# Evacuation of the second gate/up accumulator banks in the fast-product pair of the feed-forward layer

A Trainium2 kernel in Tile, reviewed for correctness before it was run.

## The reference

~~~python
import jax, jax.numpy as jnp
from jax import lax
import numpy as np
D_MODEL = 1024
BATCH = 1
SEQ = 512
DEPTH = 2
CHUNK = 64
Q_BLOCK = 128
D_MIX = D_MODEL
N_HEADS = 8
QK_NOPE = 64
QK_ROPE = 32
QK_DIM = QK_NOPE + QK_ROPE
V_DIM = 64
Q_LORA = 384
KV_LORA = 256
ATTN_W = N_HEADS * V_DIM
CONV_W = D_MIX - ATTN_W
CONV_K = 31
D_FF = 2816
ROPE_THETA = 10000.0
EPS = 1e-6
IN_COLS = Q_LORA + KV_LORA + QK_ROPE + 2 * CONV_W
kernel_name = "hymba_mla_conformer_conv_macaron"
def rms_norm(x, g):
    xf = x.astype(jnp.float32)
    y = xf * lax.rsqrt(jnp.mean(xf * xf, axis=-1, keepdims=True) + EPS)
    return (y * g.astype(jnp.float32)).astype(x.dtype)
def layer_norm(x, g, b):
    xf = x.astype(jnp.float32)
    mu = jnp.mean(xf, axis=-1, keepdims=True)
    xc = xf - mu
    y = xc * lax.rsqrt(jnp.mean(xc * xc, axis=-1, keepdims=True) + EPS)
    return (y * g.astype(jnp.float32) + b.astype(jnp.float32)).astype(x.dtype)
def swiglu(x, w_gate, w_up, w_down):
    return (jax.nn.silu(x @ w_gate) * (x @ w_up)) @ w_down
def rope_tables(seq_len):
    pos = jnp.arange(seq_len, dtype=jnp.float32)
    inv_freq = 1.0 / (ROPE_THETA ** (jnp.arange(0, QK_ROPE, 2, dtype=jnp.float32) / QK_ROPE))
    ang = pos[:, None] * inv_freq[None, :]
    return jnp.cos(ang), jnp.sin(ang)
def apply_rope(x, cos, sin):
    xf = x.astype(jnp.float32)
    half = QK_ROPE // 2
    x1, x2 = xf[..., :half], xf[..., half:]
    c, s = cos[None, :, None, :], sin[None, :, None, :]
    out = jnp.concatenate([x1 * c - x2 * s, x1 * s + x2 * c], axis=-1)
    return out.astype(x.dtype)
def chunk_causal_attention(q, k, v):
    b, h, s, _ = q.shape
    scale = QK_DIM ** -0.5
    outs = []
    for i in range(s // Q_BLOCK):
        q0 = i * Q_BLOCK
        k_end = q0 + Q_BLOCK
        qs = q[:, :, q0:k_end]
        ks = k[:, :, :k_end]
        vs = v[:, :, :k_end]
        scores = jnp.einsum('bhqd,bhkd->bhqk', qs, ks).astype(jnp.float32) * scale
        q_chunk = (q0 + jnp.arange(Q_BLOCK)) // CHUNK
        k_chunk = jnp.arange(k_end) // CHUNK
        allowed = k_chunk[None, :] <= q_chunk[:, None]
        scores = jnp.where(allowed[None, None], scores, -1e30)
        probs = jax.nn.softmax(scores, axis=-1).astype(vs.dtype)
        outs.append(jnp.einsum('bhqk,bhkd->bqhd', probs, vs))
    out = jnp.concatenate(outs, axis=1)
    return out.reshape(b, s, h * V_DIM)
def mla_group(c_q_raw, c_kv_raw, k_pe_raw, q_lat_g, w_uq, kv_lat_g, w_ukv, q_g, k_g, cos, sin):
    b, s, _ = c_q_raw.shape
    q = (rms_norm(c_q_raw, q_lat_g) @ w_uq).reshape(b, s, N_HEADS, QK_DIM)
    kv = (rms_norm(c_kv_raw, kv_lat_g) @ w_ukv).reshape(b, s, N_HEADS, QK_NOPE + V_DIM)
    k_nope, v = kv[..., :QK_NOPE], kv[..., QK_NOPE:]
    k_pe = jnp.broadcast_to(k_pe_raw[:, :, None, :], (b, s, N_HEADS, QK_ROPE))
    k = jnp.concatenate([k_nope, k_pe], axis=-1)
    q = rms_norm(q, q_g)
    k = rms_norm(k, k_g)
    q = jnp.concatenate([q[..., :QK_NOPE], apply_rope(q[..., QK_NOPE:], cos, sin)], axis=-1)
    k = jnp.concatenate([k[..., :QK_NOPE], apply_rope(k[..., QK_NOPE:], cos, sin)], axis=-1)
    q = jnp.transpose(q, (0, 2, 1, 3))
    k = jnp.transpose(k, (0, 2, 1, 3))
    v = jnp.transpose(v, (0, 2, 1, 3))
    return chunk_causal_attention(q, k, v)
def conv_group(u_raw, conv_w, conv_b, ln_g, ln_b):
    a, g = u_raw[..., :CONV_W], u_raw[..., CONV_W:]
    u = a * jax.nn.sigmoid(g)
    y = lax.conv_general_dilated(
        u, conv_w[:, None, :].astype(u.dtype),
        window_strides=(1,), padding=[(CONV_K - 1, 0)],
        dimension_numbers=('NWC', 'WIO', 'NWC'),
        feature_group_count=CONV_W)
    y = y + conv_b
    return jax.nn.silu(layer_norm(y, ln_g, ln_b))
def setup_inputs(seed: int = 0) -> dict:
    key = jax.random.key(seed)
    ks = jax.random.split(key, 24)
    L, D, F = DEPTH, D_MODEL, D_FF
    def w(k, shape, fan_in):
        return jax.random.normal(k, shape, jnp.float32) * (fan_in ** -0.5)
    def gain(k, shape):
        return 1.0 + 0.02 * jax.random.normal(k, shape, jnp.float32)
    def bias(k, shape):
        return 0.02 * jax.random.normal(k, shape, jnp.float32)
    return {
        "x": jax.random.normal(ks[0], (BATCH, SEQ, D), jnp.float32),
        "ffn1_norm": gain(ks[1], (L, D)),
        "ffn1_w_gate": w(ks[2], (L, D, F), D),
        "ffn1_w_up": w(ks[3], (L, D, F), D),
        "ffn1_w_down": w(ks[4], (L, F, D), F),
        "mix_norm": gain(ks[5], (L, D)),
        "w_in": w(ks[6], (L, D, IN_COLS), D),
        "q_latent_norm": gain(ks[7], (L, Q_LORA)),
        "w_uq": w(ks[8], (L, Q_LORA, N_HEADS * QK_DIM), Q_LORA),
        "kv_latent_norm": gain(ks[9], (L, KV_LORA)),
        "w_ukv": w(ks[10], (L, KV_LORA, N_HEADS * (QK_NOPE + V_DIM)), KV_LORA),
        "q_norm": gain(ks[11], (L, QK_DIM)),
        "k_norm": gain(ks[12], (L, QK_DIM)),
        "conv_w": w(ks[13], (L, CONV_K, CONV_W), CONV_K),
        "conv_b": bias(ks[14], (L, CONV_W)),
        "conv_ln_g": gain(ks[15], (L, CONV_W)),
        "conv_ln_b": bias(ks[16], (L, CONV_W)),
        "w_out": w(ks[17], (L, D_MIX, D), D_MIX),
        "ffn2_norm": gain(ks[18], (L, D)),
        "ffn2_w_gate": w(ks[19], (L, D, F), D),
        "ffn2_w_up": w(ks[20], (L, D, F), D),
        "ffn2_w_down": w(ks[21], (L, F, D), F),
        "post_norm": gain(ks[22], (L, D)),
    }
def reference(x, ffn1_norm, ffn1_w_gate, ffn1_w_up, ffn1_w_down, mix_norm, w_in,
              q_latent_norm, w_uq, kv_latent_norm, w_ukv, q_norm, k_norm,
              conv_w, conv_b, conv_ln_g, conv_ln_b, w_out,
              ffn2_norm, ffn2_w_gate, ffn2_w_up, ffn2_w_down, post_norm):
    cos, sin = rope_tables(x.shape[1])
    o_kv = Q_LORA
    o_pe = Q_LORA + KV_LORA
    o_cv = Q_LORA + KV_LORA + QK_ROPE
    for l in range(DEPTH):
        x = x + 0.5 * swiglu(rms_norm(x, ffn1_norm[l]), ffn1_w_gate[l], ffn1_w_up[l], ffn1_w_down[l])
        h = rms_norm(x, mix_norm[l])
        p = h @ w_in[l]
        attn = mla_group(p[..., :o_kv], p[..., o_kv:o_pe], p[..., o_pe:o_cv],
                         q_latent_norm[l], w_uq[l], kv_latent_norm[l], w_ukv[l],
                         q_norm[l], k_norm[l], cos, sin)
        conv = conv_group(p[..., o_cv:], conv_w[l], conv_b[l], conv_ln_g[l], conv_ln_b[l])
        x = x + jnp.concatenate([attn, conv], axis=-1) @ w_out[l]
        x = x + 0.5 * swiglu(rms_norm(x, ffn2_norm[l]), ffn2_w_gate[l], ffn2_w_up[l], ffn2_w_down[l])
        x = rms_norm(x, post_norm[l])
    return x
_drawn_inputs = setup_inputs
def setup_inputs(seed=0):
    import zlib
    import numpy as np
    out = dict(_drawn_inputs(seed))
    spreads = {}
    factors = {'ffn1_norm': 4.232,
     'mix_norm': 4.034,
     'q_latent_norm': 8.0,
     'kv_latent_norm': 8.0,
     'q_norm': 8.0,
     'k_norm': 8.0,
     'conv_ln_g': 4.113,
     'conv_ln_b': 4.689,
     'ffn2_norm': 5.259}
    for name, (base, spread) in spreads.items():
        noise = np.random.default_rng([zlib.crc32(name.encode()), seed]).standard_normal(out[name].shape)
        drawn = base * np.exp(spread * noise) if base else spread * noise
        out[name] = __import__('jax').numpy.asarray(drawn.astype(out[name].dtype))
    for name, factor in factors.items():
        out[name] = (out[name] * factor).astype(out[name].dtype)
    return out
~~~

## The kernel before

This version passed the check below.

Parts that the change does not touch are left out, as marked.

~~~python
from contextlib import ExitStack, nullcontext
import concourse.bass as bass
import concourse.tile as tile
from concourse import mybir
from concourse._compat import with_exitstack
FP = mybir.dt.float32
FR = mybir.dt.float32r
BF = mybir.dt.bfloat16
I32 = mybir.dt.int32
AF = mybir.ActivationFunctionType
ALU = mybir.AluOpType
AX = mybir.AxisListType
P = 128
D = 1024
S = 512
L = 2
KD = D // P
NT = S // P
H = 8
DN = 64
DR = 32
DQ = DN + DR
DV = 64
QL = 384
KVL = 256
CW = 512
CK = 31
F = 2816
NF = F // P
EPS = 1e-6
WC = 1024
HS = S // 2
RING = 35
WIDE = 6
NP = 3
NC = 2
CHUNKS = ((0, 2), (2, 5), (5, 8), (8, 11))
CONV = "DAAD"
AHEAD = 2
PAUSE = 16
SEQ = "q0 R c1 q1 q2 qo k kt tt uq uk c2 c3"
POOLW = "wo"
QFOLD = 0
GLUP = 0
EARLY = "s"
PRELOAD = 1
E1 = 0
YP = 1
E2 = 2
E3 = 3
WOG = 3
WAKE = 10
KS = (0, 2, 4, 6, 1, 3, 5, 7)
WOP = 4
EVP = "DAD"
ORDER = "t0s1p3v4o5"
JOINED = ("b21", "t3", "t4")
VECS = [("g1", 8), ("gm", 8), ("g2", 8), ("gp", 8), ("gql", 3), ("gkl", 2),
        ("cw", 4 * CK), ("cb", 4), ("lg", 4), ("lb", 4), ("gq", 1), ("gk", 1)]
VOFF = {}
# ... lines 61 to 64 left out
VN = _o
CCOS, CSIN, CID = 0, 64, 128
CN = 256
@with_exitstack
def encoder_kernel(ctx: ExitStack, tc: tile.TileContext, xT, consts, vecs, rgain, wgu1, wd1, wdq1,
                   wcv, wql, wkl, wuq, wkv, wout, wgu2, wd2, wdq2, out):
    nc = tc.nc
    PSUM = bass.MemoryType.PSUM
    cpool = ctx.enter_context(tc.tile_pool(name="const", bufs=1))
    ring = ctx.enter_context(tc.tile_pool(name="ring", bufs=RING))
    tmps = ctx.enter_context(tc.tile_pool(name="tmps", bufs=5))
    wpool = ctx.enter_context(tc.tile_pool(name="w", bufs=4))
    small = ctx.enter_context(tc.tile_pool(name="small", bufs=2))
    psum = ctx.enter_context(tc.tile_pool(name="psum", bufs=7, space=PSUM))
# ... lines 79 to 82 left out
    def slot(dt=FP, w=S):
        return ring.tile([P, w], dt, tag="r", name=nm("r"))
    def tmp(w=S, dt=FP):
        return tmps.tile([P, w], dt, tag="t", name=nm("t"))
    def bank():
        return psum.tile([P, S], FP, tag="ps", name=nm("ps"))
    def tiny(tag, w, dt=FP):
        return small.tile([P, w], dt, tag=tag, name=nm(tag))
    V, A, G, T = nc.vector, nc.scalar, nc.gpsimd, nc.tensor
    x = cpool.tile([P, KD, S], FP, name="x")
    cst = cpool.tile([P, CN], FP, name="cst")
    vec = cpool.tile([P, L, VN], FP, name="vec")
    rg = cpool.tile([P, L, 2, DR], FP, name="rg")
    first_gain = cpool.tile([P, KD], FP, name="first_gain")
# ... lines 97 to 99 left out
    ones = cpool.tile([P, P], FP, name="ones")
# ... lines 101 to 105 left out
    minus_half = cpool.tile([P, H], FP, name="minus_half")
    V.memset(minus_half, -0.5)
    onesm = cpool.tile([P, P], FP, name="onesm")
    V.memset(onesm, 1.0 / CW)
    mrow = cpool.tile([P, P], BF, name="mrow")
    V.memset(mrow, 0.0)
    V.memset(mrow[0:1, 0:64], 1.0)
    mneg = cpool.tile([P, 64], BF, name="mneg")
# ... lines 114 to 118 left out
    def load_w(src, w, kind=""):
        raw = wpool.tile([P, WC], FP, tag="raw", name=nm("raw"), bufs=3)
        nc.sync.dma_start(out=raw[:, :w], in_=src)
        hi = wpool.tile([P, WC], FR, tag="wh", name=nm("wh"))
        order["cast"] = A.copy(hi[:, :w], raw[:, :w]).ins
        lo = low()
        if kind == "sum":
# ... lines 126 to 128 left out
        (G if kind in POOLW.split() else V).tensor_tensor(lo[:, :w], raw[:, :w], hi[:, :w].bitcast(FP),
                                                          ALU.subtract)
        return hi, lo
    def low():
        return wpool.tile([P, WC], FR, tag="wl", name=nm("wl"))
    order = {}
    def mm3(o, lh, ll, rh, rl, first, last, free=False):
        T.matmul(o, lh, rh, start=first, stop=False, skip_group_check=free)
        T.matmul(o, lh, rl, start=False, stop=False, skip_group_check=free)
        order["mm"] = T.matmul(o, ll, rh, start=False, stop=last, skip_group_check=free).ins
        return order["mm"]
    def split(src, made=slot):
        hi, lo = made(FR), made(FR)
        order["high"] = A.copy(hi, src).ins
        order["evicted"] = V.tensor_tensor(lo, src, hi.bitcast(FP), ALU.subtract).ins
        return hi, lo
    def split_scaled(src, scale, w=S, p=P):
        hi, lo = slot(FR, w), slot(FR, w)
        order["split"] = A.activation(hi[:p], src, AF.Copy, scale=scale).ins
        V.scalar_tensor_tensor(lo[:p], src, scale, hi[:p].bitcast(FP), ALU.mult, ALU.subtract)
        return hi, lo
    def rsqrt(y, ve):
        return G.tensor_tensor(y, ve, minus_half[:, 0:y.shape[1]], ALU.pow).ins
    class Stats:
        def __init__(self):
            self.acc = self.tail = None
        def add(self, src, scale=1.0, last=False, eng=None, apart=False):
            if self.acc is None:
                self.acc = slot()
                A.activation(self.acc, src, AF.Square, scale=scale)
                return
            sq = tmp()
            A.activation(sq, src, AF.Square, scale=scale)
            if apart:
# ... lines 163 to 165 left out
        def sums(self):
            ps = bank()
            parts = [self.acc] + ([self.tail] if self.tail is not None else [])
            for part in parts:
                for t in range(NT):
                    order["sums"] = T.matmul(ps[:, t:t + 1], part[:, t * P:(t + 1) * P], ones[:, 0:1],
                                             start=part is self.acc and (t == 0 or len(parts) == 1),
                                             stop=part is parts[-1], skip_group_check=len(parts) > 1).ins
            return ps[:, 0:NT]
        def token(self, n):
            self.ve = small.tile([P, NT], FP, tag="vtok", name=nm("vtok"), bufs=4)
            V.tensor_scalar(self.ve, self.sums(), 1.0 / n, EPS, ALU.mult, ALU.add)
            r = small.tile([P, NT], FP, tag="rtok", name=nm("rtok"), bufs=4)
            rsqrt(r, self.ve)
            return r
    def spread(r):
        dg = tmp()
        V.tensor_tensor(dg.rearrange("p (t j) -> p t j", t=NT),
                        ident[:, None, :].to_broadcast([P, NT, P]),
                        r[:, :, None].to_broadcast([P, NT, P]), ALU.mult)
        ps = bank()
        order["spread"] = T.matmul(ps, ones, dg, start=True, stop=True).ins
        return ps
    def spread_sb(r):
        ps = spread(r)
        R = slot()
        A.copy(R, ps)
        return R
    def group(o, w, rhs, ks, n, ts=slice(0, S)):
# ... lines 195 to 197 left out
    def groups(srcs, rhs, ws=None):
        ws = ws or [load_w(src, WC) for src in srcs]
        os = [bank() for _ in srcs]
        for ks in (range(KD - 1), range(KD - 1, KD)):
            for o, w in zip(os, ws):
                group(o, w, rhs, ks, KD)
        return os
    def split_into(q, src, w=WC):
        hi = wpool.tile([P, WC], FR, tag="wh", name=nm("wh"))
        A.copy(hi[:, :w], src[:, :w])
        lo = low()
        order["lo"] = V.tensor_tensor(lo[:, :w], src[:, :w], hi[:, :w].bitcast(FP), ALU.subtract).ins
        return hi, lo
    def ffn(l, gx, norm, wgu, wd, wdq, gain, done, w0=None, halved=KD):
        with tc.tile_pool(name="f", bufs=4) as fpool:
            ffn_body(fpool, l, gx, norm, wgu, wd, wdq, gain, done, w0, halved)
    def ffn_body(fpool, l, gx, norm, wgu, wd, wdq, gain, done, w0, halved):
        def quarter():
            return fpool.tile([P, WC], FP, tag="fr", name=nm("fr"), bufs=4)
        def late():
            return wpool.tile([P, WC], FP, tag="raw", name=nm("raw"), bufs=3)
        def wide(t):
            return t.rearrange("p (j t) -> p j t", j=2)
        def quarters(w, n, first=False):
            a = quarter(), quarter() if first else late(), quarter(), quarter()
            for q in range(4):
                nc.sync.dma_start(out=a[q][:, :n], in_=w[q])
# ... lines 225 to 232 left out
            for k in KS:
                for gu, o in enumerate(os):
                    w = ws[k % 2]
                    c = slice(gu * 512 + k // 2 * P, gu * 512 + (k // 2 + 1) * P)
                    mm3(o, w[0][:, c], w[1][:, c], gx[k][0], gx[k][1], k == KS[0], k == KS[-1])
        def plain_out(os, R):
            t = tmp()
            V.tensor_tensor(t, os[0], R, ALU.mult)
            s = tmp()
            A.activation(s, t, AF.Silu)
            u = tmp()
            V.tensor_tensor(u, os[1], R, ALU.mult)
            V.tensor_tensor(u, u, s, ALU.mult)
            return split(u)
        def after(name):
            return tc.issue_after(order[name]) if name in order else nullcontext()
        X = {n: [] for n in ("b11", "b21", "b22", "t1", "t2", "t3", "t4")}
        def operands(R):
            def joined(src):
                both = fpool.tile([P, 2, S], FR, tag="xj", name=nm("xj"), bufs=WIDE)
                A.copy(both[:, :, 0:HS], src)
                V.tensor_tensor(both[:, :, HS:S], src, both[:, :, 0:HS].bitcast(FP), ALU.subtract)
                return both
            def halved(src, own=False):
                hi, lo = (fpool.tile([P, S], FR, tag="xs", name=nm("xs"), bufs=2) if own else slot(FR)
                          for _ in range(2))
                h3, l3 = (v.rearrange("p (j t) -> p j t", j=2) for v in (hi, lo))
                A.copy(h3, src)
                V.tensor_tensor(l3, src, h3.bitcast(FP), ALU.subtract)
                return hi, lo
            def diff(a, b, op=ALU.subtract):
                t = tmp().rearrange("p (j t) -> p j t", j=2)
                V.tensor_tensor(t, a, b, op)
                return t
            for i in range(2):
                e, o = wide(quarter()), wide(quarter())
                for j in range(2):
                    for par, t in ((0, e), (1, o)):
                        m = 4 * i + 2 * j + par
                        V.scalar_tensor_tensor(t[:, j], x[:, m, :], gain[:, m:m + 1], R, ALU.mult, ALU.mult)
                        yield
                b11, b12, b21, b22 = (v[:, :, h * HS:(h + 1) * HS] for v in (e, o) for h in range(2))
                for n, src in (("b11", b11), ("b21", b21)):
                    X[n].append((joined if n in JOINED else halved)(src))
                    yield
                t3 = diff(b12, b22)
                yield
                t2 = diff(t3, b11)
                yield
                X["t2"].append((joined if "t2" in JOINED else halved)(t2))
                yield
                X["t3"].append((joined if "t3" in JOINED else halved)(t3))
                yield
                t1 = diff(b11, b12)
                yield
                X["t1"].append((joined if "t1" in JOINED else halved)(t1))
                yield
                t4 = diff(b21, t2, ALU.add)
                yield
                X["t4"].append((joined if "t4" in JOINED else halved)(t4))
                yield
                X["b22"].append(halved(b22, i == 1))
                yield
        def product(o, w, n, start, stop):
            with tc.issue_after(order["pe"]):
                for gu in range(2):
                    for k in range(4):
                        hi, lo = X[n][k // 2]
                        t = slice(k % 2 * HS, (k % 2 + 1) * HS)
                        c = slice(gu * 512 + k * P, gu * 512 + (k + 1) * P)
                        last = mm3(o[:, gu * HS:(gu + 1) * HS], w[0][:, c], w[1][:, c], hi[:, t], lo[:, t],
                                   start and gu == 0 and k == 0, stop and k == 3, True)
            order["pe"] = last
        def product_joined(os, w, n, start):
            with tc.issue_after(order["pe"]):
                for gu, o in enumerate(os):
                    for k in range(4):
                        both = X[n][k // 2][:, k % 2]
                        c = slice(gu * 512 + k * P, gu * 512 + (k + 1) * P)
                        T.matmul(o, w[0][:, c], both, start=start and k == 0, stop=False, skip_group_check=True)
                        last = T.matmul(o[:, 0:HS], w[1][:, c], both[:, 0:HS], start=False, stop=k == 3,
                                        skip_group_check=True).ins
            order["pe"] = last
        def parts(os):
            return [(slice(gu * HS, (gu + 1) * HS), o[:, 0:HS], o[:, HS:S]) for gu, o in enumerate(os)]
        def copied(o, src):
            A.copy(o, src)
            return o
        def subtracted(w, src, n=WC):
            lo = fpool.tile([P, WC], FR, tag="ls", name=nm("ls"), bufs=2)
            A.activation(lo[:, :n], src[:, :n], AF.Copy, scale=-1.0)
            G.dma_start(out=lo[:, :n], in_=w, accum_op=ALU.add)
            return lo
        def summed(w, src, n=WC, lo=None):
            lo = subtracted(w, src, n) if lo is None else lo
            hi = wpool.tile([P, WC], FR, tag="wh", name=nm("wh"))
            A.copy(hi[:, :n], src[:, :n])
            return hi, lo
        def pair(p, quartered):
            a11, a12, a21, a22, s3 = quarters(wgu[l, p], WC, p == CHUNKS[0][1])
            bx, by, bz = bank(), (bank(), bank()), (bank(), bank())
            product(bx, split_into("a11", a11), "b11", True, True)
            a = copied(tmp(), bx)
            product_joined(by, summed(wgu[l, p, 1], a12), "b21", True)
            with after("first"):
                V.tensor_tensor(s3, a11, a21, ALU.add)
                V.tensor_tensor(a21, a21, a22, ALU.add)
                V.tensor_tensor(a11, a11, a21, ALU.add)
                V.tensor_tensor(a12, a12, a11, ALU.add)
            s = tmp()
            for c, main, rest in parts(by):
                V.tensor_tensor(a[:, c], a[:, c], main, ALU.add)
                V.tensor_tensor(a[:, c], a[:, c], rest, ALU.add)
                if c.start == 0:
                    A.activation(s[:, 0:HS], a[:, 0:HS], AF.Silu)
            V.tensor_tensor(s[:, 0:HS], s[:, 0:HS], a[:, HS:S], ALU.mult)
            product(bx, split_into("s2", a11), "t2", False, True)
            r2 = wide(fpool.tile([P, WC], FP, tag="e", name=nm("e"), bufs=1))
            copied(r2[:, 0], bx)
            product_joined(bz, split_into("s3", s3), "t3", True)
            d = tmp()
            for c, main, rest in parts(bz):
                A.copy(d[:, c], main)
                V.tensor_tensor(d[:, c], d[:, c], rest, ALU.add)
            product(bx, split_into("s1", a21), "t1", False, True)
            copied(r2[:, 1], bx)
            order["first"] = V.tensor_tensor(r2[:, 1], d, r2[:, 1], ALU.subtract).ins
            product_joined(bz, summed(wgu[l, p, 3], a22), "t4", False)
            for c, main, rest in parts(bz):
                V.tensor_tensor(r2[:, 0, c], main, r2[:, 0, c], ALU.subtract)
                V.tensor_tensor(r2[:, 0, c], rest, r2[:, 0, c], ALU.add)
            s2 = tmp()
            s2v = s2.rearrange("p (h t) -> p h t", h=2)
            A.activation(s2v, r2[:, :, 0:HS], AF.Silu)
            V.tensor_tensor(s2v, s2v, r2[:, :, HS:S], ALU.mult)
            product(bx, split_into("s4", a12), "b22", False, True)
            A.activation(s[:, HS:S], bx[:, 0:HS], AF.Silu)
            V.tensor_tensor(s[:, HS:S], s[:, HS:S], bx[:, HS:S], ALU.mult)
            if not quartered:
                return [split(s), split(s2)]
            h0, h1 = slice(0, HS), slice(HS, S)
            b = slot(FR)
            A.copy(b[:, h0], s[:, h0])
            V.tensor_tensor(b[:, h1], s[:, h0], b[:, h0].bitcast(FP), ALU.subtract)
            b2 = split(s2)
            u, v = fpool.tile([P, S], FP, tag="u", name=nm("u"), bufs=1), tmp()
            V.tensor_tensor(u[:, h0], s[:, h1], s2[:, h1], ALU.subtract)
            order["u0"] = V.tensor_tensor(u[:, h1], u[:, h0], s[:, h0], ALU.subtract).ins
            V.tensor_tensor(v[:, h0], s[:, h0], s[:, h1], ALU.subtract)
            V.tensor_tensor(v[:, h1], s2[:, h0], u[:, h1], ALU.add)
            us = split(u)
            order["u"] = order["evicted"]
            vs = split(v)
            order["v"], order["vh"] = order["evicted"], order["high"]
            return [{"b11": (b[:, h0], b[:, h1]), "b21": [w[:, h0] for w in b2], "b22": [w[:, h1] for w in b2],
                     "t3": [w[:, h0] for w in us], "t2": [w[:, h1] for w in us],
                     "t1": [w[:, h0] for w in vs], "t4": [w[:, h1] for w in vs]}]
        def down(act, chunk):
            n = 2 * NP * P
            for g in range(2):
                a11, a12, a21, a22, s3 = quarters(wdq[l, g, chunk], n)
                px, py, pz = bank(), bank(), bank()
                def times(o, src, name, start, q=None, lo=None):
                    hi, lo = split_into(name, src, n) if q is None else summed(wdq[l, g, chunk, q], src, n, lo)
                    with tc.issue_after(order["pe"]):
                        for k in range(NP):
                            for i in range(2):
                                c = slice((i * NP + k) * P, (i * NP + k + 1) * P)
                                last = mm3(o[:, i * HS:(i + 1) * HS], hi[:, c], lo[:, c], *act[k][name],
                                           start and k == 0 and i == 0, k == NP - 1, True)
                    order["pe"] = last
                def add(row, h, o, sign):
                    v = x[:, 4 * g + 2 * (1 - row):4 * g + 2 * (1 - row) + 2, h * HS:(h + 1) * HS]
                    return V.scalar_tensor_tensor(v, o.rearrange("p (m t) -> p m t", m=2), 0.5 * sign, v, ALU.mult,
                                                  ALU.add).ins
                times(px, a11, "b11", True)
                with after("u0"):
                    add(0, 0, px, 1)
                times(py, a12, "b21", True, 1)
                with after("u"):
                    add(0, 0, py, 1)
                with after("first") if g else nullcontext():
                    V.tensor_tensor(s3[:, :n], a11[:, :n], a21[:, :n], ALU.add)
                with after("first"):
                    V.tensor_tensor(a21[:, :n], a21[:, :n], a22[:, :n], ALU.add)
                    V.tensor_tensor(a11[:, :n], a11[:, :n], a21[:, :n], ALU.add)
                times(px, a11, "t2", False)
                order["second"] = add(1, 0, px, -1)
                with after("second" if g == 0 else "first"):
                    V.tensor_tensor(a12[:, :n], a12[:, :n], a11[:, :n], ALU.add)
                lo = subtracted(wdq[l, g, chunk, 3], a22, n)
                with after("u"):
                    times(pz, s3, "t3", True)
                add(1, 1, pz, 1)
                with after("v"), after("vh"):
                    times(px, a21, "t1", False)
                    order["first"] = add(1, 1, px, -1)
                    times(pz, a22, "t4", False, 3, lo)
                    add(1, 0, pz, 1)
                with after("v"), after("vh"):
                    times(px, a12, "b22", False)
                add(0, 1, px, 1)
        steps = None
        def scaled(os, R):
            nonlocal steps
            steps = operands(R)
            for o in os:
                act.append(plain_out(o, R))
        def advance(n):
            for _ in range(n):
                next(steps, None)
        for p0, p1 in CHUNKS:
            f0, fn = 2 * p0, 2 * (p1 - p0)
            act = []
            last = p1 == NF // 2
            for p in range(p0, p1):
                if p == 0:
                    os = []
                    for r in range(2):
                        ws = w0[2 * r:2 * r + 2] if w0 else [load_w(wgu[l, p, 2 * r + q], WC) for q in range(2)]
                        os.append([bank(), bank()])
                        if w0 and not r:
                            plain_first(os[r], ws)
                        elif w0:
                            plain(os[r][:1], ws, range(KD))
                            plain([None] + os[r][1:], ws, range(KD // 2))
                            with tc.issue_after(order["mm"]):
                                norm()
                            with after("sums"):
                                plain([None] + os[r][1:], ws, range(KD // 2, KD))
                        else:
                            plain(os[r], ws, range(KD - 1))
                            plain(os[r], ws, range(KD - 1, KD))
                            if not w0:
                                R = norm()
                    if not w0:
                        scaled(os, R)
                elif p < CHUNKS[0][1]:
                    for r in range(2):
                        ws = [load_w(wgu[l, p, 2 * r + q], WC) for q in range(2)]
                        o = [bank(), bank()]
                        if w0 and not r:
                            with tc.issue_after(order["mm"]):
                                plain(o[:1], ws, KS[:KD // 4])
                            with tc.issue_after(order["mm"]):
                                R = norm()
                            with after("spread"):
# ... lines 480 to 497 left out
            for m in range(halved if last else KD):
# ... lines 499 to 504 left out
                if p0 == 0:
                    advance(2)
                    if norm.after:
                        with tc.issue_after(order["evicted"]):
                            norm.after(m)
                order["evicted"] = V.scalar_tensor_tensor(x[:, m, :], pd, 0.5, x[:, m, :], ALU.mult, ALU.add).ins
                if last:
                    done(m)
            if last:
                ms = range(halved, KD)
                ws = [load_w(wd[l, m, :, f0 * P:(f0 + fn) * P], fn * P) for m in ms]
                for h in range(2):
                    ts = slice(h * HS, (h + 1) * HS)
                    for m, w in zip(ms, ws):
                        pd = bank()
                        group(pd[:, 0:HS], w, act, range(fn), fn, ts)
                        V.scalar_tensor_tensor(x[:, m, ts], pd[:, 0:HS], 0.5, x[:, m, ts], ALU.mult, ALU.add)
                        done(m, h)
            if p0 == 0:
# ... lines 524 to 529 left out
    def mix(l, gx, norm, done):
        with tc.tile_pool(name="k", bufs=4) as kpool:
            mix_body(kpool, l, gx, norm, done)
    def mix_body(kpool, l, gx, norm, done):
        u, order = [], {}
        def kept(dt=FP):
            return kpool.tile([P, S], dt, tag="m", name=nm("m"), bufs=2 * WIDE)
        ys = [None if kind == "D" else kpool.tile([P, S], FP, tag="y", name=nm("y"), bufs=2) for kind in CONV]
        def glu(pa, pg):
            tg = tmp()
            V.tensor_tensor(tg, pg, R, ALU.mult)
            sg = tmp()
            order["gate"] = A.activation(sg, tg, AF.Sigmoid).ins
            ta = tmp()
            V.tensor_tensor(ta, pa, R, ALU.mult)
            uc = kept()
# ... lines 546 to 555 left out
        KW = KVL + DR
# ... lines 557 to 561 left out
        q = kpool.tile([P, NT, H, DQ], FP, tag="q", name=nm("q"), bufs=1)
        kn = kpool.tile([P, NT, H, DQ], FP, tag="kn", name=nm("kn"), bufs=1)
        cq, wkl_, sk, ckc, ratio = (tiny(n, NT) for n in ("cq", "wkl", "sk", "ckc", "ratio"))
        ssh = small.tile([P, NT, H], FP, tag="ssh", name=nm("ssh"))
        ssk = small.tile([P, NT, H], FP, tag="ssk", name=nm("ssk"))
# ... lines 567 to 574 left out
        def latent_k():
# ... lines 576 to 585 left out
            for t in range(NT):
                A.copy(ckl[t // 2][:, t % 2], pk[t][:, :KVL])
                A.copy(cke[:, t], pk[t][:, KVL:KW])
                j = tmp()
                A.activation(j[:, :KVL], pk[t][:, :KVL], AF.Square, accum_out=ssl[:, t:t + 1])
                j = tmp()
                A.activation(j[:, :DR], pk[t][:, KVL:KW], AF.Square, accum_out=sspe[:, t:t + 1])
        tabs = []
        for side in range(2):
            tb = small.tile([P, 4, NT, 16], FP, tag=f"tab{side}", name=nm("tab"), bufs=1)
# ... lines 596 to 600 left out
        def rope(v, tb, h):
# ... lines 602 to 604 left out
            w = nt * h * 16
            s1, s2 = tmp(), tmp()
            for i, src in enumerate((x1, x2, x1, x2)):
                a = (s1, s2)[i // 2][:, i % 2 * w:(i % 2 + 1) * w]
                a = a.rearrange("p (t h j) -> p t h j", t=nt, h=h)
                V.tensor_tensor(a, src, tb[:, i, :, None, :].to_broadcast([P, nt, h, 16]), ALU.mult)
                m.append(a)
            V.tensor_tensor(x1, m[0], m[1], ALU.subtract)
            V.tensor_tensor(x2, m[2], m[3], ALU.add)
        def turn_latent_k():
# ... lines 615 to 632 left out
        def queries():
            wq = [load_w(wuq[l, :, k * 768:(k + 1) * 768], 768, "uq") for k in range(3)]
            for t in range(NT):
                for hf in range(2):
                    hs = slice(hf * 4, hf * 4 + 4)
                    ps = bank()
                    for k in range(3):
                        ts_ = slice(t * P, (t + 1) * P)
                        cs = slice(hf * 384, (hf + 1) * 384)
                        mm3(ps[:, :384], cqT[k][0][:, ts_], cqT[k][1][:, ts_],
                            wq[k][0][:, cs], wq[k][1][:, cs], k == 0, k == 2)
                    A.copy(q[:, t, hs], ps[:, :384].rearrange("p (h d) -> p h d", h=4))
                    j = tmp()
                    A.activation(j[:, :384], ps[:, :384], AF.Square)
                    V.tensor_reduce(ssh[:, t, hs], j[:, :384].rearrange("p (h d) -> p h d", h=4),
                                    axis=AX.X, op=ALU.add)
                V.tensor_scalar(ssh[:, t], ssh[:, t], cq[:, t:t + 1], None, ALU.add)
                scq = small.tile([P, H], FP, tag="scq", name=nm("scq"), bufs=5)
# ... lines 651 to 665 left out
        def keys():
            wk = load_w(wkv[l, 0], WC, "uk")
            for t in range(NT):
                ps = up_kv(wk, t)
                A.copy(kn[:, t, :, 0:DN], ps.rearrange("p (h d) -> p h d", h=H))
                j = tmp()
                A.activation(j, ps, AF.Square)
                V.tensor_reduce(ssk[:, t], j.rearrange("p (h d) -> p h d", h=H), axis=AX.X, op=ALU.add)
                V.tensor_scalar(ssk[:, t], ssk[:, t], ckc[:, t:t + 1], None, ALU.add)
                sck = small.tile([P, H], FP, tag="sck", name=nm("sck"))
                order["keys"] = rsqrt(sck, ssk[:, t])
                scp = small.tile([P, H], FP, tag="scp", name=nm("scp"))
# ... lines 678 to 680 left out
                V.tensor_tensor(kn[:, t, :, DN:DQ], cke[:, t, None, :].to_broadcast([P, H, DR]),
                                scp[:, :, None].to_broadcast([P, H, DR]), ALU.mult)
        first = groups([wcv[l, 0], wcv[l, 1]], gx)
        rm = norm()
        for step in SEQ.split():
            if step == "R":
                R = norm()
                glu(*first)
            elif step[0] == "c":
                conv_in(int(step[1]))
# ... lines 691 to 698 left out
        def turn(h):
# ... lines 700 to 705 left out
            for t in range(NT):
                order["turned"] = T.transpose(ps[0:DQ, t * P:(t + 1) * P], kn[:, t, h], ident).ins
            kT = slot()
            V.tensor_scalar(kT[0:DQ], ps[0:DQ], gk, None, ALU.mult)
            heads[h]["qk"] = qT, kT
        def scores(h):
            qT, kT = heads[h]["qk"]
            b01, b2, b3 = bank(), bank(), bank()
            if h % 2 == 0:
                heads[h]["sums"] = small.tile([P, NT, 2], FP, tag="sums", name=nm("sums"), bufs=3)
            sums = heads[h - h % 2]["sums"]
            mx = small.tile([P, NT], FP, tag="mx", name=nm("mx"), bufs=3)
# ... lines 718 to 720 left out
            for i in range(NT):
                n = (i + 1) * P
                o = (b01[:, 0:128], b01[:, 128:384], b2[:, 0:384], b3)[i]
                T.matmul(o, qT[0:DQ, i * P:(i + 1) * P], kT[0:DQ, 0:n], start=True, stop=False)
                heads[h]["s"] = T.matmul(o[:, n - 64:n], mrow, mneg, start=False, stop=True).ins
                V.tensor_reduce(mx[:, i:i + 1], o, axis=AX.X, op=ALU.max, negate=True)
                p = ps[i]
# ... lines 728 to 733 left out
        def turn_p(h):
            pi = heads[h]["p"]
            pt = []
            for js, eng in (((0,), EVP[0]), ((1, 3), EVP[1]), ((2,), EVP[2])):
# ... lines 738 to 740 left out
                for j in js:
                    for i in range(j, NT):
                        heads[h]["t"] = T.transpose(ps[:, o:o + P], pi[i][:, j * P:(j + 1) * P], ident).ins
                        o += P
                    pt.append((j, sb[:, o - (NT - j) * P:o]))
                (A.copy if eng == "A" else V.tensor_copy)(sb[:, 0:o], ps[:, 0:o])
            heads[h]["pt"] = [p for _, p in sorted(pt, key=lambda e: e[0])]
        def values(h):
# ... lines 749 to 757 left out
            rs = small.tile([P, NT, 2], FP, tag="rs", name=nm("rs"))
            V.reciprocal(rs, heads[h - 1]["sums"])
            o = tmp()
            V.tensor_tensor(o.rearrange("p (t h d) -> p t h d", t=NT, h=2), po,
                            rs[:, :, :, None].to_broadcast([P, NT, 2, DV]), ALU.mult)
# ... lines 763 to 771 left out
        STAGES = [({"t": turn, "s": scores, "p": turn_p, "v": values, "o": turn_out}[c], int(d)) for c, d in zip(ORDER[::2], ORDER[1::2])]
# ... lines 773 to 793 left out
        for c in range(4):
            kind = CONV[c]
            acc = psum.tile([P, S], FP, tag="cv", name=nm("cv"), bufs=1) if kind == "D" else ys[c]
            tap = lambda k: cw[:, c * CK + k:c * CK + k + 1]
            A.activation(acc, u[c], AF.Identity, scale=tap(CK - 1), bias=cb[:, c:c + 1])
            for k in range(CK - 2, -1, -1):
# ... lines 800 to 803 left out
                pr = kpool.tile([P, S], FP, tag="pr", name=nm("pr"), bufs=3)
# ... lines 805 to 808 left out
                with tc.issue_after(order["keys"]) if s >= PAUSE or c > 1 else nullcontext():
                    order["conv"] = G.tensor_tensor(acc[:, s:], acc[:, s:], pr[:, s:], ALU.add).ins
            if kind == "D":
                A.copy(u[c], acc)
                ys[c] = u[c]
        early = []
# ... lines 815 to 819 left out
        early_groups(range(E1))
        ysum = tmp()
        G.tensor_tensor(ysum, ys[0], ys[1], ALU.add)
        G.tensor_tensor(ysum, ysum, ys[2], ALU.add)
# ... lines 824 to 830 left out
        for c in range(4):
            V.tensor_tensor(ys[c], ys[c], pm, ALU.subtract)
            st.add(ys[c], eng=V)
        r = st.token(CW)
# ... lines 835 to 839 left out
        for c in range(4):
            z = tmp()
            V.tensor_tensor(z, ys[c], pr, ALU.mult)
            s = tmp()
            A.activation(s, z, AF.Silu, bias=lb[:, c:c + 1], scale=lg[:, c:c + 1])
            cv.append(split(s))
        ac = at + cv
        for m0 in range(0, KD, WOG):
            ms = range(m0, min(m0 + WOG, KD))
            os = [bank() for _ in ms] if m0 else early
            for ks in (range(4), range(4, KD)) if m0 else (range(4, KD),):
                for m, o in zip(ms, os):
                    if m >= len(wo):
                        wo.append(load_w(wout[l, m], WC, "wo"))
                    group(o, wo[m], ac, ks, KD)
            for m, o in zip(ms, os):
                V.tensor_tensor(x[:, m, :], x[:, m, :], o, ALU.add)
                done(m)
    class Finish:
# ... lines 859 to 862 left out
        def done(self, m, h=None):
            g = self.gp[:, m:m + 1]
            if h is None:
                self.st.add(x[:, m, :])
                A.activation(x[:, m, :], x[:, m, :], AF.Copy, scale=g)
                return
            ts = slice(h * HS, (h + 1) * HS)
            sq = tmp(HS)
            A.activation(sq, x[:, m, ts], AF.Square)
            if m < KD - 1:
# ... lines 873 to 875 left out
            if h == 0:
                self.ss = psum.tile([P, S], FP, tag="cv", name=nm("cv"), bufs=1)
                self.xg[m] = tmp()
            V.tensor_scalar(self.xg[m][:, ts], x[:, m, ts], g, None, ALU.mult)
            self.part(h, self.st.acc[:, ts], True)
# ... lines 881 to 889 left out
            self.r.append(r)
        def part(self, h, src, first):
            for t in range(2):
                i = T.matmul(self.ss[:, 2 * h + t:2 * h + t + 1], src[:, t * P:(t + 1) * P], ones[:, 0:1],
                             start=first and h == 0 and t == 0, stop=not first, skip_group_check=True)
            return i.ins
        def turn(self, t):
            turned = []
            for b in range(2):
                ps = bank()
                for i in range(4):
                    order["turn"] = T.transpose(ps[:, i * P:(i + 1) * P], self.xg[4 * b + i][:, t * P:(t + 1) * P],
                                                ident).ins
                turned.append(ps)
            self.out.append(turned)
        def __call__(self):
            opool = ctx.enter_context(tc.tile_pool(name="o", bufs=NT))
# ... lines 907 to 909 left out
            for t in range(NT):
                r = self.r[t // 2][:, t % 2:t % 2 + 1]
                o = opool.tile([P, D], FP, tag="o", name=nm("o"))
# ... lines 913 to 919 left out
    w0 = [tuple(wpool.tile([P, WC], t, tag=tag, name=nm(tag), bufs=n)
                for t, tag, n in ((FP, "raw", 3), (FR, "wh", 4), (FR, "wl", 4))) for _ in range(2)]
    def half_w(q, gu):
        raw, hi, lo = (v[:, gu * 512:(gu + 1) * 512] for v in w0[q])
        nc.sync.dma_start(out=raw, in_=wgu1[0, 0, q, :, gu * 512:(gu + 1) * 512])
        A.copy(hi, raw)
        V.tensor_tensor(lo, raw, hi.bitcast(FP), ALU.subtract)
    for m in KS:
        if m:
# ... lines 929 to 957 left out
    for l in range(L):
# ... lines 959 to 967 left out
        if l + 1 < L:
# ... lines 969 to 978 left out
            class NormPost(Norm):
                def __call__(self):
                    if self.r is None:
# ... lines 982 to 987 left out
                        self.r = small.tile([P, NT], FP, tag="rtok", name=nm("rtok"), bufs=4)
# ... lines 989 to 991 left out
                    R = spread_sb(self.r)
# ... lines 993 to 1002 left out
def kernel(**inputs):
# ... lines 1004 to 1065 left out
    args = [nc.dram_tensor(k, v.shape, mybir.dt.from_np(v.dtype), kind="ExternalInput").ap()
            for k, v in arrays.items()]
    args.append(nc.dram_tensor("out_x", (S, D), FP, kind="ExternalOutput").ap())
# ... lines 1069 to 1073 left out
~~~

## The change

In `pair`, the two `bz` banks hold the t3 product, each as a main half and a correction half. The new code has ScalarE copy each whole bank into its own temporary. VectorE then adds the two halves in SBUF and subtracts the running `bx` sum held in `r2[:, 1]`. This takes VectorE off the PSUM evacuation path, so the t4 accumulation into the same banks waits only for two ScalarE copies.

~~~diff
--- before.py
+++ after.py
@@ -349,15 +349,15 @@
             product(bx, split_into("s2", a11), "t2", False, True)
             r2 = wide(fpool.tile([P, WC], FP, tag="e", name=nm("e"), bufs=1))
             copied(r2[:, 0], bx)
             product_joined(bz, split_into("s3", s3), "t3", True)
-            d = tmp()
-            for c, main, rest in parts(bz):
-                A.copy(d[:, c], main)
-                V.tensor_tensor(d[:, c], d[:, c], rest, ALU.add)
+            d = [copied(tmp(), o) for o in bz]
+            for t in d:
+                V.tensor_tensor(t[:, 0:HS], t[:, 0:HS], t[:, HS:S], ALU.add)
             product(bx, split_into("s1", a21), "t1", False, True)
             copied(r2[:, 1], bx)
-            order["first"] = V.tensor_tensor(r2[:, 1], d, r2[:, 1], ALU.subtract).ins
+            for t, (c, _, _) in zip(d, parts(bz)):
+                order["first"] = V.tensor_tensor(r2[:, 1, c], t[:, 0:HS], r2[:, 1, c], ALU.subtract).ins
             product_joined(bz, summed(wgu[l, p, 3], a22), "t4", False)
             for c, main, rest in parts(bz):
                 V.tensor_tensor(r2[:, 0, c], main, r2[:, 0, c], ALU.subtract)
                 V.tensor_tensor(r2[:, 0, c], rest, r2[:, 0, c], ALU.add)
~~~

## The check

The check is the build for the chip, then a run in the instruction-level simulator with its race detector on. The run must end, and the outputs must be finite and agree with the reference within bounds. The ways it can end:

A. it passes
B. a data race: two accesses to the same memory (SBUF, PSUM or DRAM) that nothing orders, a PSUM bank conflict among them
C. a semaphore race: a wait that different increments can meet, or an increment or clear that is not ordered with a wait and can change what the wait sees
D. deadlock or hang: instructions wait on each other for ever, whether the build finds the cycle, the simulator stops, or the run times out
E. NaN or inf turns up in an output or on the way
F. wrong values: finite, but they differ from the reference by more than the check allows
G. a read of memory that was never written or still holds another tile's data, or an access out of bounds
H. the build refuses the kernel: no space, an operand or instruction that the hardware rules do not allow, or a check of the builder such as low-precision accumulation
I. the chip stops the program with an error

## The review, before the run

**Temporary slots (`tmps`, tag "t", `bufs=5`).** This resource changes most, since `d` was one tile and is now two.
- In `pair`, `a` is written first and last read by `V.tensor_tensor(s[:, 0:HS], s[:, 0:HS], a[:, HS:S], ALU.mult)`, which precedes the change.
- At the first write of the second `d` tile, the live tiles in code order are `s`, `d[0]` and `d[1]`: three of five.
- The last read of both `d` tiles is the `order["first"]` loop, before `s2 = tmp()`. From there `s` and `s2` are live, plus `v` in the quartered branch, so three again.
- `u` comes from `fpool`, and `split` draws from `ring`, so neither uses this tag.
- The `operands` generator also takes temporaries through `diff`. `pair` indexes `X[n][k // 2]` up to 1 for every name through "b22", so both halves must have been traced before the first `pair` finishes. `pair` itself advances nothing.
- Slots go out in first-write order and every shown ordering edge points to an earlier instruction. The oldest pending instruction can therefore always obtain its slot, and no cycle appears.

**PSUM banks `bz`.** Banks in use are `bx`, two `by` and two `bz`, unchanged.
- The t3 pass writes all 512 columns: `T.matmul(o, w[0][:, c], both, ...)` covers the whole bank. The second matmul adds into `o[:, 0:HS]`.
- A full-bank read therefore meets no unwritten column. The old code already read both halves at this point.
- The t4 pass uses `start=False` and accumulates on the same banks, so it must follow the reads. Tile orders the ScalarE reads before those PE writes, by bank, as it did for the old mixture of ScalarE and VectorE reads.
- VectorE no longer touches `bz` before t4, so there is one fewer reader to order.

**Read-after-write on the new tiles.** ScalarE writes `t`, then VectorE updates `t[:, 0:HS]` in place from `t[:, HS:S]`, then reads it again. Tile tracks all of these. The in-place output exactly matches its first input and does not overlap the second.

**Layout of `r2[:, 1]`.** `copied(r2[:, 1], bx)` places gate in columns 0:256 and up in 256:512. `parts(bz)` yields `c` as 0:256 for bank 0 and 256:512 for bank 1, and `zip(d, parts(bz))` keeps that pairing. Each subtraction has [128, 256] operands on all sides. Both halves of `r2[:, 1]` are rewritten before `A.activation(s2v, r2[:, :, 0:HS], AF.Silu)` and the multiply by `r2[:, :, HS:S]`.

**Ordering handle `order["first"]`.** It now names the second of two VectorE subtractions. Later `after("first")` blocks place VectorE adds behind it in the queue. Those adds concern weight tiles with their own tracked dependencies. The edge is a NoSync edge pointing backward to the same engine, so it cannot close a cycle if each tag has room for everything live in code order, and it does not carry a needed data dependency.

**Numerics.** The old result was (copy of main + rest) − `r2[:, 1]`, and the new one is the same fp32 operations in the same order. ScalarE's fp32 copy of the correction half is the only extra step and does not round.

**Operand rules.** ScalarE reads PSUM and writes fp32 SBUF. The VectorE inputs are both SBUF and start at partition 0. Previously the add took one PSUM input. The Trainium skill's VectorE page warns about two SBUF inputs starting in different quadrants, which does not arise here.

**Python names.** `t`, `c` and `_` are loop variables local to `pair`, and none is read later with an older meaning. `copied` returns its destination, as the existing `a = copied(tmp(), bx)` relies on.

**Space.** No pool grows; `tmps` still has five slots.

**Least trusted place.** The doubled use of the five-slot temporary tag, next to code left out around the `pair` calls. Only a long-lived temporary held across `pair` could overfill it. It would take three of them, and nothing shown holds even one.

Chances: A 94%, B 1%, C 0.5%, D 2%, E 0.5%, F 1%, G 0.5%, H 0.5%, I 0%.

Forecast: A

## The result

The version passed the check. It also gave the right result on a Trainium2 chip.

## An earlier try

An earlier version of this change deadlocked:

~~~text
DeadlockException: Deadlock detected!
Tile tab2369_13382 (needed by I-13383, InstTensorTensor from kernel.py::597) is waiting for a slot of tag 'tab0' of pool 'small' (bufs=1); all of that tag's slots are held by tab647_3862.
Tile tab2370_13387 (needed by I-13388, InstTensorTensor from kernel.py::597) is waiting for a slot of tag 'tab1' of pool 'small' (bufs=1); all of that tag's slots are held by tab648_3867.
Tile r267_1447 (needed by I-1449, InstTensorTensor from kernel.py::143) is waiting for a slot of tag 'r' of pool 'ring' (bufs=34); all of that tag's slots are held by r116_586, r117_587, r125_621, r126_622, r137_670, r138_671, r181_945, r182_948, r183_949, r186_958, r187_959, r188_962, r189_963, r220_1187, r221_1190, r222_1191, r225_1200, r226_1201, r227_1204, r228_1205, r259_1429, r260_1432, r261_1433, r264_1442, r265_1443, r266_1446, r69_408, r70_409, r87_492, r88_493, r91_501, r92_502, r95_510, r96_511.
Tile fr312_1808 (needed by I-1812, InstDMACopy from kernel.py::224) is waiting for a slot of tag 'fr' of pool 'f' (bufs=4); all of that tag's slots are held by fr270_1452, fr290_1629, fr292_1631, fr293_1632.
[cut]
~~~

From that version to this one:

~~~diff
--- before.py
+++ after.py
@@ -24,19 +24,19 @@
 QL = 384
 KVL = 256
 CW = 512
 CK = 31
 F = 2816
 NF = F // P
 EPS = 1e-6
 WC = 1024
 HS = S // 2
-RING = 34
+RING = 35
 WIDE = 6
 NP = 3
 NC = 2
 CHUNKS = ((0, 2), (2, 5), (5, 8), (8, 11))
 CONV = "DAAD"
 AHEAD = 2
 PAUSE = 16
 SEQ = "q0 R c1 q1 q2 qo k kt tt uq uk c2 c3"
 POOLW = "wo"
@@ -66,19 +66,19 @@
 CCOS, CSIN, CID = 0, 64, 128
 CN = 256
 @with_exitstack
 def encoder_kernel(ctx: ExitStack, tc: tile.TileContext, xT, consts, vecs, rgain, wgu1, wd1, wdq1,
                    wcv, wql, wkl, wuq, wkv, wout, wgu2, wd2, wdq2, out):
     nc = tc.nc
     PSUM = bass.MemoryType.PSUM
     cpool = ctx.enter_context(tc.tile_pool(name="const", bufs=1))
     ring = ctx.enter_context(tc.tile_pool(name="ring", bufs=RING))
-    tmps = ctx.enter_context(tc.tile_pool(name="tmps", bufs=6))
+    tmps = ctx.enter_context(tc.tile_pool(name="tmps", bufs=5))
     wpool = ctx.enter_context(tc.tile_pool(name="w", bufs=4))
     small = ctx.enter_context(tc.tile_pool(name="small", bufs=2))
     psum = ctx.enter_context(tc.tile_pool(name="psum", bufs=7, space=PSUM))
     uid = [0]
     def nm(s):
         uid[0] += 1
         return f"{s}{uid[0]}"
     def slot(dt=FP, w=S):
         return ring.tile([P, w], dt, tag="r", name=nm("r"))
~~~

## Why

**Result.** The run passed, and the chip gave the right result. The earlier try differs in two constants only, `RING` and the `tmps` bufs count. The same body of `pair` passes with the other constants, so the changed lines alone do not cause that deadlock.

**The ring is exactly full.** In the earlier try (`RING` 34, `tmps` 6), the waiter is r267 and all 34 slots are held.
- Fourteen holders fit the operands. `halved` takes two slots per call. "b11", "t2" and "t1" are not in `JOINED` and are made for both `i`, which gives 12. "b22" takes ring slots only for `i == 0`, which adds 2. The names fit too: r87, r91 and r95 are four apart, as t2, t1 and b22 are in the generator.
- The other twenty fit the quartered results. Each such `pair` keeps `b`, two from `b2`, two from `us` and two from `vs`, seven in all. The names form groups of seven with the same gaps: r181–183 and r186–189, r220–222 and r225–228, then r259–261 and r264–266 with r267 missing.
- So r267 is the low half from `vs = split(v)` in the third group. Line 143 of the message, counted in the listing, is the `order["evicted"]` line of `split`.

In code order all 34 holders are first written before r267. `down` reads all three results through `act[k]` (k below `NP` = 3), so that work comes after the third pair. The operand slots are kept for later chunks. The waiter thus waits for slots that only later code releases. 14 + 21 = 35 slots are needed, and 35 is what the passing version has. The tab0, tab1 and fr waiters have higher instruction numbers than r267, which fits work stuck behind it. The message does not prove each link, and part of it is cut.

**Five temporaries are enough.** `d` is now two tiles, at `d = [copied(tmp(), o) for o in bz]`. `a` is dead by then, so `s`, `d[0]` and `d[1]` are live: three of five. Both `d` tiles are last read by the subtraction loop, before `s2 = tmp()`. A slip that kept `d` alive into the tail would raise the count to five in the quartered branch (`s`, `s2`, `v` and two `d` tiles). Not run.

**The `bz` banks.** The copies are written before `product_joined(bz, ..., "t4", False)`, so Tile orders the bank reads before the accumulating writes. Copying after that call would take in t4 as well (not run). The t3 pass writes all 512 columns through `T.matmul(o, w[0][:, c], both, ...)`, so the whole-bank copy reads nothing unwritten. The Trainium skill's page "PSUM — Partial Sum Buffer" states that ScalarE reads and writes leave the accumulate bits to TensorE, so t4 still adds.

**Layout and arithmetic.** `zip(d, parts(bz))` pairs gate with columns 0:256 and up with 256:512, which matches `bx`. Swapping the pair would give finite wrong values (not run). The sum is still main + rest − `r2[:, 1]` in fp32, in the same order.

**Not settled.** No run shows `RING` 35 with `tmps` 6, or `tmps` 4. No timing is shown. The lines around the `pair` calls are left out, so the ring count rests on the printed slot list and the visible helpers.

## On a chip

The check counts a PSUM bank conflict as a race and reported none. A conflict would matter on a chip: the skill page "PSUM — Partial Sum Buffer" says colliding accesses to one bank and quadrant are not arbitrated, end in an error status and can return wrong data. For this version the reported chip run gave the right result, which fits Tile's ordering of the `bz` accesses in the code. How often the chip was run is not shown.

## The review in hindsight

The forecast was right. The deciding step was the live count of the "t" tag: "`s`, `d[0]` and `d[1]`: three of five", together with the last read of `d` before `s2 = tmp()`. The bank check, that t3 writes every column and the copies precede t4, also holds.

One step is weaker than it reads: "Slots go out in first-write order and every shown ordering edge points to an earlier instruction. The oldest pending instruction can therefore always obtain its slot". That follows only if each tag has room for everything live at that point in code order. The earlier try has the same order and the same edges, yet r267 found no slot.

Among the SBUF tags, the review counted only the one that the change enlarges. It passed over the ring with "`split` draws from `ring`, so neither uses this tag". The change leaves ring use and `RING` alone, so the conclusion stands, but the deadlock margin that mattered was there. Fourteen operand slots from `halved` plus seven per quartered pair, times three, gives 35 of 35 from visible lines. "Least trusted place" therefore named a tag with two slots to spare at the counted points of `pair` rather than the one with none.

## What to carry to other kernels

When a change needs more tiles of one tag, count the live tiles of that tag at its peak, and also count any tag that gives up a slot to make room. Here the same body that passes with 35 ring slots and five temporaries deadlocked with 34 and six, with a ring tile waiting. If every ordering edge points to an earlier instruction, first-write order prevents a deadlock when the peak in code order fits the slots, so add up long-lived operands and results kept for a later stage. When reading a deadlock message, group the holders by the code that makes them and look for the one group that is incomplete.
